# Relative-position bias for neighbourhood attention: one banded row per head in scratch, and a bias tile shared by both query tiles

A Trainium2 kernel in raw Bass, reviewed for correctness before it was run.

## The reference

~~~python
import jax, jax.numpy as jnp
from jax import lax
import numpy as np
D_MODEL = 1024
BATCH = 1
SEQ = 256
DEPTH = 2
GRID_W = 64
CTX_LEN = 256
NA_HEADS = 8
NA_HEAD_DIM = 64
NA_WIDTH = NA_HEADS * NA_HEAD_DIM
NA_KR_MAX = 8
NA_KC = 16
SC_WIDTH = D_MODEL - NA_WIDTH
SC_CONV_W = 3
IN_WIDTH = 3 * NA_WIDTH + 3 * SC_WIDTH
CONF_CONV_W = 31
N_EXPERTS = 16
N_GROUPS = 4
EXPERTS_PER_GROUP = N_EXPERTS // N_GROUPS
TOP_K = 2
EXPERT_FF = 512
N_EVEN = (DEPTH + 1) // 2
N_ODD = DEPTH // 2
EPS = 1e-6
kernel_name = "hybrid_natten_shortconv_conformer_grouped_moe_dit"
def rms_norm(x, g):
    xf = x.astype(jnp.float32)
    y = xf * lax.rsqrt(jnp.mean(xf * xf, axis=-1, keepdims=True) + EPS)
    return (y * g.astype(jnp.float32)).astype(x.dtype)
def layer_norm(x, g, b):
    xf = x.astype(jnp.float32)
    mu = jnp.mean(xf, axis=-1, keepdims=True)
    var = jnp.mean(jnp.square(xf - mu), axis=-1, keepdims=True)
    y = (xf - mu) * lax.rsqrt(var + EPS) * g.astype(jnp.float32) + b.astype(jnp.float32)
    return y.astype(x.dtype)
def modulate(h, shift, scale):
    return h * (1 + scale) + shift
def depthwise_conv(x, w):
    k, ch = w.shape
    return lax.conv_general_dilated(
        x, w[:, None, :].astype(x.dtype), window_strides=(1,),
        padding=[((k - 1) // 2, k // 2)],
        dimension_numbers=("NWC", "WIO", "NWC"), feature_group_count=ch)
def split_heads(t):
    return t.reshape(t.shape[0], t.shape[1], NA_HEADS, NA_HEAD_DIM)
def neighbourhood_attention(q, k, v, k_ctx, v_ctx, rpb):
    b, s, h, dh = q.shape
    rows = s // GRID_W
    kr = min(NA_KR_MAX, rows)
    scale = dh ** -0.5
    qg = q.reshape(b, rows, GRID_W, h, dh)
    kg = k.reshape(b, rows, GRID_W, h, dh)
    vg = v.reshape(b, rows, GRID_W, h, dh)
    cols = np.arange(GRID_W)
    col_start = np.clip(cols - NA_KC // 2, 0, GRID_W - NA_KC)
    col_idx = col_start[:, None] + np.arange(NA_KC)[None, :]
    dc = col_idx - cols[:, None] + (NA_KC - 1)
    rpb_c = rpb.astype(jnp.float32)[:, :, dc]
    def row_block(r):
        rs = jnp.clip(r - kr // 2, 0, rows - kr)
        q_r = lax.dynamic_index_in_dim(qg, r, axis=1, keepdims=False)
        k_rows = lax.dynamic_slice_in_dim(kg, rs, kr, axis=1)
        v_rows = lax.dynamic_slice_in_dim(vg, rs, kr, axis=1)
        k_nb = k_rows[:, :, col_idx]
        v_nb = v_rows[:, :, col_idx]
        dr = rs + jnp.arange(kr) - r + (NA_KR_MAX - 1)
        bias = jnp.transpose(rpb_c[:, dr], (0, 2, 1, 3))
        s_loc = jnp.einsum("bwhd,brwkhd->bhwrk", q_r, k_nb).astype(jnp.float32) * scale + bias[None]
        s_loc = s_loc.reshape(b, h, GRID_W, kr * NA_KC)
        s_ctx = jnp.einsum("bwhd,blhd->bhwl", q_r, k_ctx).astype(jnp.float32) * scale
        p = jax.nn.softmax(jnp.concatenate([s_loc, s_ctx], axis=-1), axis=-1).astype(v.dtype)
        p_loc = p[..., :kr * NA_KC].reshape(b, h, GRID_W, kr, NA_KC)
        p_ctx = p[..., kr * NA_KC:]
        return (jnp.einsum("bhwrk,brwkhd->bwhd", p_loc, v_nb)
                + jnp.einsum("bhwl,blhd->bwhd", p_ctx, v_ctx))
    out = lax.map(row_block, jnp.arange(rows))
    return jnp.transpose(out, (1, 0, 2, 3, 4)).reshape(b, s, h * dh)
def context_attention(q, k, v):
    b, l, h, dh = q.shape
    s = jnp.einsum("blhd,bmhd->bhlm", q, k).astype(jnp.float32) * dh ** -0.5
    p = jax.nn.softmax(s, axis=-1).astype(v.dtype)
    return jnp.einsum("bhlm,bmhd->blhd", p, v).reshape(b, l, h * dh)
SPLITS = [NA_WIDTH, 2 * NA_WIDTH, 3 * NA_WIDTH, 3 * NA_WIDTH + SC_WIDTH, 3 * NA_WIDTH + 2 * SC_WIDTH]
def even_mixer(hx, hc, w_in, rpb, conv_w, w_out, ctx_live):
    q, k, v, gb, gc, hb = jnp.split(hx @ w_in, SPLITS, axis=-1)
    if ctx_live:
        qc, k_c, v_c, gbc, gcc, hbc = jnp.split(hc @ w_in, SPLITS, axis=-1)
    else:
        k_c, v_c = jnp.split(hc @ w_in[:, NA_WIDTH:3 * NA_WIDTH], 2, axis=-1)
    k_c, v_c = split_heads(k_c), split_heads(v_c)
    a_x = neighbourhood_attention(split_heads(q), split_heads(k), split_heads(v), k_c, v_c, rpb)
    b_x = gb * depthwise_conv(gc * hb, conv_w)
    y_x = jnp.concatenate([a_x, b_x], axis=-1) @ w_out
    if not ctx_live:
        return y_x, None
    a_c = context_attention(split_heads(qc), k_c, v_c)
    b_c = gbc * depthwise_conv(gcc * hbc, conv_w)
    y_c = jnp.concatenate([a_c, b_c], axis=-1) @ w_out
    return y_x, y_c
def conformer_conv(h, pw1_w, pw1_b, dw_w, dw_b, ln_g, ln_b, pw2_w, pw2_b):
    a, g = jnp.split(h @ pw1_w + pw1_b, 2, axis=-1)
    u = a * jax.nn.sigmoid(g)
    u = depthwise_conv(u, dw_w) + dw_b
    u = jax.nn.silu(layer_norm(u, ln_g, ln_b))
    return u @ pw2_w + pw2_b
def route(t, router_w, router_b):
    n = t.shape[0]
    scores = jax.nn.sigmoid((t @ router_w).astype(jnp.float32))
    sel = (scores + router_b.astype(jnp.float32)).reshape(n, N_GROUPS, EXPERTS_PER_GROUP)
    grp_score = jnp.sum(lax.top_k(sel, TOP_K)[0], axis=-1)
    g_star = jnp.argmax(grp_score, axis=-1)
    in_grp = jnp.take_along_axis(sel, g_star[:, None, None], axis=1)[:, 0]
    _, loc = lax.top_k(in_grp, TOP_K)
    idx = g_star[:, None] * EXPERTS_PER_GROUP + loc
    w = jnp.take_along_axis(scores, idx, axis=-1)
    w = w / jnp.sum(w, axis=-1, keepdims=True)
    return jnp.sum(jax.nn.one_hot(idx, N_EXPERTS, dtype=jnp.float32) * w[..., None], axis=1)
def moe_ffn(h, router_w, router_b, w1, w3, w2):
    shape = h.shape
    t = h.reshape(-1, shape[-1])
    gates = route(t, router_w, router_b).astype(t.dtype)
    out = jnp.zeros_like(t)
    for e in range(N_EXPERTS):
        y = (jax.nn.silu(t @ w1[e]) * (t @ w3[e])) @ w2[e]
        out = out + gates[:, e:e + 1] * y
    return out.reshape(shape)
def setup_inputs(seed: int = 0) -> dict:
    key = jax.random.key(seed)
    ks = iter(jax.random.split(key, 32))
    nrm = lambda shape, s: jax.random.normal(next(ks), shape, jnp.float32) * s
    d = D_MODEL
    return {
        "x": nrm((BATCH, SEQ, d), 1.0),
        "c": nrm((BATCH, d), 1.0),
        "ctx": nrm((BATCH, CTX_LEN, d), 1.0),
        "c_ctx": nrm((d,), 1.0),
        "norm1_g": 1.0 + nrm((DEPTH, d), 0.02),
        "norm2_g": 1.0 + nrm((DEPTH, d), 0.02),
        "w_mod": nrm((DEPTH, d, 6 * d), 0.5 * d ** -0.5),
        "b_mod": nrm((DEPTH, 6 * d), 0.02),
        "na_w_in": nrm((N_EVEN, d, IN_WIDTH), d ** -0.5),
        "na_rpb": nrm((N_EVEN, NA_HEADS, 2 * NA_KR_MAX - 1, 2 * NA_KC - 1), 0.02),
        "sc_conv_w": nrm((N_EVEN, SC_CONV_W, SC_WIDTH), SC_CONV_W ** -0.5),
        "ab_w_out": nrm((N_EVEN, d, d), d ** -0.5),
        "cf_pw1_w": nrm((N_ODD, d, 2 * d), d ** -0.5),
        "cf_pw1_b": nrm((N_ODD, 2 * d), 0.02),
        "cf_dw_w": nrm((N_ODD, CONF_CONV_W, d), CONF_CONV_W ** -0.5),
        "cf_dw_b": nrm((N_ODD, d), 0.02),
        "cf_ln_g": 1.0 + nrm((N_ODD, d), 0.02),
        "cf_ln_b": nrm((N_ODD, d), 0.02),
        "cf_pw2_w": nrm((N_ODD, d, d), d ** -0.5),
        "cf_pw2_b": nrm((N_ODD, d), 0.02),
        "router_w": nrm((d, N_EXPERTS), d ** -0.5),
        "router_b": nrm((N_EXPERTS,), 0.01),
        "moe_w1": nrm((DEPTH, N_EXPERTS, d, EXPERT_FF), d ** -0.5),
        "moe_w3": nrm((DEPTH, N_EXPERTS, d, EXPERT_FF), d ** -0.5),
        "moe_w2": nrm((DEPTH, N_EXPERTS, EXPERT_FF, d), EXPERT_FF ** -0.5),
        "final_g": 1.0 + nrm((d,), 0.02),
    }
def reference(x, c, ctx, c_ctx, norm1_g, norm2_g, w_mod, b_mod, na_w_in, na_rpb, sc_conv_w,
              ab_w_out, cf_pw1_w, cf_pw1_b, cf_dw_w, cf_dw_b, cf_ln_g, cf_ln_b, cf_pw2_w,
              cf_pw2_b, router_w, router_b, moe_w1, moe_w3, moe_w2, final_g):
    silu_c = jax.nn.silu(c)
    silu_cc = jax.nn.silu(c_ctx)
    cs = ctx
    for i in range(DEPTH):
        j = i // 2
        even = i % 2 == 0
        ctx_live = any(m % 2 == 0 for m in range(i + 1, DEPTH))
        mx = (silu_c @ w_mod[i] + b_mod[i])[:, None, :]
        sh1, sc1, g1, sh2, sc2, g2 = jnp.split(mx, 6, axis=-1)
        hx = modulate(rms_norm(x, norm1_g[i]), sh1, sc1)
        if even or ctx_live:
            mc = silu_cc @ w_mod[i] + b_mod[i]
            csh1, csc1, cg1, csh2, csc2, cg2 = jnp.split(mc, 6, axis=-1)
            hc = modulate(rms_norm(cs, norm1_g[i]), csh1, csc1)
        if even:
            y_x, y_c = even_mixer(hx, hc, na_w_in[j], na_rpb[j], sc_conv_w[j], ab_w_out[j], ctx_live)
        else:
            conf = (cf_pw1_w[j], cf_pw1_b[j], cf_dw_w[j], cf_dw_b[j], cf_ln_g[j], cf_ln_b[j],
                    cf_pw2_w[j], cf_pw2_b[j])
            y_x = conformer_conv(hx, *conf)
            y_c = conformer_conv(hc, *conf) if ctx_live else None
        x = x + g1 * y_x
        x = x + g2 * moe_ffn(modulate(rms_norm(x, norm2_g[i]), sh2, sc2),
                             router_w, router_b, moe_w1[i], moe_w3[i], moe_w2[i])
        if ctx_live:
            cs = cs + cg1 * y_c
            cs = cs + cg2 * moe_ffn(modulate(rms_norm(cs, norm2_g[i]), csh2, csc2),
                                    router_w, router_b, moe_w1[i], moe_w3[i], moe_w2[i])
    return rms_norm(x, final_g)
_drawn_inputs = setup_inputs
def setup_inputs(seed=0):
    import zlib
    import numpy as np
    out = dict(_drawn_inputs(seed))
    spreads = {}
    factors = {'na_rpb': 64.0,
     'cf_pw1_b': 5.407,
     'cf_ln_g': 16.992,
     'cf_ln_b': 7.218,
     'cf_pw2_b': 13.894,
     'final_g': 8.093}
    for name, (base, spread) in spreads.items():
        noise = np.random.default_rng([zlib.crc32(name.encode()), seed]).standard_normal(out[name].shape)
        drawn = base * np.exp(spread * noise) if base else spread * noise
        out[name] = __import__('jax').numpy.asarray(drawn.astype(out[name].dtype))
    for name, factor in factors.items():
        out[name] = (out[name] * factor).astype(out[name].dtype)
    return out
~~~

## The kernel before

This version passed the check below.

Parts that the change does not touch are left out, as marked.

~~~python
from contextlib import ExitStack
from dataclasses import dataclass
import concourse.bass as bass
from concourse import mybir
F32 = mybir.dt.float32
F32R = mybir.dt.float32r
I32 = mybir.dt.int32
ALU = mybir.AluOpType
ACT = mybir.ActivationFunctionType
AX = mybir.AxisListType
P = 128
D = 1024
KC = D // P
SEQ = 256
CTX = 256
NT = SEQ // P
HALF = 512
GRID_W = 64
ROWS = SEQ // GRID_W
HEADS = 8
DH = 64
NA = HEADS * DH
KCOL = 16
SC = D - NA
TAPS = 31
PAD = (TAPS - 1) // 2
EXPERTS = 16
GROUPS = 4
PER_GROUP = EXPERTS // GROUPS
FF = 512
FC = FF // P
WIDE_ROW = 4 * P
EPS = 1e-6
UNIT = 1024
RAW = 8
SPL = 6
BLOCK = 256
DENSE = 2
RING = RAW + 2 * SPL
GATE1, SHIFT2, GAIN2, SPARE = 2, 3, 4, 5
LENT = tuple(RING + v for v in (SPARE, GATE1, GAIN2, SHIFT2))
MODS = 12
SUMMED = range(2, 5)
QUAD = 32
QW = D // 4
C_ID, C_TRI, C_ROW = 0, P, 2 * P
C_MASK = C_ROW + WIDE_ROW
C_PRIO = C_MASK + GRID_W
C_LOW = C_PRIO + GROUPS
C_OFF = C_LOW + PER_GROUP ** 2
C_STACK = C_OFF + PER_GROUP ** 2
C_KEY = C_STACK + QUAD
C_FULL = C_KEY + EXPERTS
C_N = C_FULL + EXPERTS
R_C, R_CC, R_G, R_B, R_CONV, R_PW1, R_DWB, R_LNG, R_LNB = 0, 8, 16, 24, 40, 52, 68, 76, 84
R_N = 92
R_EARLY = R_CONV
FIXED = (4, 8)
FIXED_KEY = (2.0 ** 17, 2.0 ** 16)
SHIFTS = 4
STEPS = (TAPS + SHIFTS - 1) // SHIFTS
REP = SEQ + SHIFTS * (STEPS - 1)
UPAD = SEQ + 32
BW, BY, BX, BT, BG = (0, 1), (2, 3), (4, 5), 6, 7
def first_stream():
# ... lines 66 to 71 left out
    def among(name_cols, mods_, before):
# ... lines 73 to 78 left out
        for i, u in enumerate(units):
            here = before(i + 1) - before(i)
            out.extend(m[:here])
            del m[:here]
            out.append(u)
        out.extend(m)
    mod(0)
# ... lines 86 to 102 left out
FIRST = first_stream()
SECOND = second_stream()
SECOND_U = len(FIRST)
MOD_AT = [base + i for base, stream in ((0, FIRST), (SECOND_U, SECOND)) for i, u in enumerate(stream) if by_tensor(u)]
# ... lines 107 to 110 left out
W_IN = sum(u[0] == "w" and u[1] == "in" for u in FIRST)
W_FIRST = sum(u[0] == "w" for u in FIRST)
W_SECOND = sum(u[0] == "w" for u in SECOND)
SECOND_W = W_FIRST
SECOND_AT = [SECOND_U + i for i, u in enumerate(SECOND) if not by_tensor(u)]
SLOTS = 64
CAP = {"D": 2 * SLOTS, "S": SLOTS, "P": SLOTS // 2}
SUBS = {"D": ((0, 0), (0, 1)), "S": ((0, 0), (0, 1)), "P": ((0, 0), (0, 1), (1, 0), (1, 1))}
SPREAD_AT = {"D": (4, 6), "S": (4, 6), "P": (3, 5, 7, 9)}
@dataclass(frozen=True)
class Item:
    kind: str
    places: tuple
    batch: int
# ... lines 125 to 127 left out
    def turns(self):
        return 2 if self.kind == "D" else 1
    @property
    def slot(self):
        return self.turn * SLOTS
    @property
    def subs(self):
        return SUBS[self.kind]
class Plan:
    def __init__(self, batches):
# ... lines 138 to 172 left out
D_, S_, P_ = CAP["D"], CAP["S"], CAP["P"]
MAIN = Plan([[("S", 0, (0,), (1,))],
# ... lines 175 to 179 left out
OVER = Plan([[("D", S_, (0,))],
# ... lines 181 to 186 left out
TURNS = max(MAIN.n_turns, OVER.n_turns)
BATCH_MAX = max(MAIN.batch_n + OVER.batch_n)
N_UNITS = MAIN.n_units
# ... lines 190 to 218 left out
SLOT, BEFORE, FILLED, FILLS = ring_plan()
SPILL_RING = SPL
class Pass:
    def __init__(self, L, i, sems, base):
        self.L, self.i, self.sems, self.base = L, i, sems, base
        self.plan = (MAIN, OVER)[i]
    def wait(self, eng, name, k):
        eng.wait_ge(self.sems[name], self.base * MAIN.total[name] + k)
    def sem(self, name):
        return self.sems[name]
# ... lines 229 to 242 left out
def program(nc, x, c, ctx, c_ctx, norm1_g, norm2_g, w_mod, b_mod, na_w_in, na_rpb, sc_conv_w, ab_w_out,
            cf_pw1_w, cf_pw1_b, cf_dw_w, cf_dw_b, cf_ln_g, cf_ln_b, cf_pw2_w, cf_pw2_b, router_w, router_b,
            moe_w1, moe_w3, moe_w2, final_g, consts, bias_scratch, mod_scratch, out):
    with ExitStack() as stack:
        def sb(name, shape, dt=F32):
            return stack.enter_context(nc.sbuf_tensor(name, shape, dt))
        def sem(name):
            return stack.enter_context(nc.semaphore(name))
        ring_at = nc.sbuf_base + 31 & ~31
        sb("ring", [P, RING, UNIT])
        mods_at = nc.sbuf_base
        mods = sb("mods", [P, 6 * D])
        assert mods_at == ring_at + RING * UNIT * 4
        xres = sb("xres", [P, NT, D])
        keep_at = nc.sbuf_base
# ... lines 258 to 262 left out
        gnr = sb("gnr", [P, 3, QW])
        cst = sb("cst", [P, C_N])
        ones = sb("ones", [P, P])
        cols = sb("cols", [P, R_N])
        wq = sb("wq", [P, D // QUAD, STEPS])
        rw = sb("rw", [P, KC, QUAD])
# ... lines 269 to 272 left out
        flag = sb("flag", [P, 2, EXPERTS + 1], I32)
        pair = sb("pair", [P, KC, QUAD])
        room = nc.sbuf_usable_end - nc.sbuf_base - 64
        arena = nc.sbuf_base + 31 & ~31
        sb("arena", [P, room // 4])
        def at(name, shape, kb, dt=F32, base=None):
            n = 4
            for s in shape[1:]:
                n *= s
            where = (arena if base is None else base) + int(kb * 1024)
            assert base is not None or int(kb * 1024) + n <= room, (name, kb, room)
            return nc.alloc_sbuf_tensor_at(name, shape, dt, offset=where)
        raw = at("slots", [P, RING + 6, UNIT], 0, base=ring_at)
        whi = at("whi", [P, SPL, UNIT], RAW * UNIT * 4 / 1024, F32R, base=ring_at)
        wlo = at("wlo", [P, SPL, UNIT], (RAW + SPL) * UNIT * 4 / 1024, F32R, base=ring_at)
        hThi = at("hThi", [P, 2, KC, SEQ], 0, F32R)
        hTlo = at("hTlo", [P, 2, KC, SEQ], 16, F32R)
        hx = at("hx", [P, NT, D], 32)
        hc = at("hc", [P, NT, D], 40)
        ctxt = at("ctxt", [P, NT, D], 52)
        early = at("early", [R_EARLY, P], 0)
        stage = at("stage", [R_N - R_EARLY, P], 48.5)
        early_rows = at("early_rows", [P, 2, QW], 20)
        smod = at("smod", [P, 2 * KC, 2], 68.5)
        xT = (at("xT", [P, KC, SEQ], 60), at("ctxT", [P, KC, SEQ], 0, base=mods_at))
        dwsort = at("dwsort", [STEPS, SHIFTS * D], 8)
        rpbt = at("rpbt", [HEADS * 7, P], 48)
        mod_acc = (at("mod_acc0", [P, D], 64.25), at("mod_acc1", [P, D], 68.65625))
        shrow = (at("shrow0", [P, P], 0), at("shrow1", [P, P], 24.25))
        kT = at("kT", [P, 4, SEQ + CTX], 32)
        vv = at("vv", [P, 4, NA], 40)
        khi = at("khi", [P, 4, SEQ + CTX], 8, F32R)
        klo = at("klo", [P, 4, SEQ + CTX], 24, F32R)
        qhi = at("qhi", [P, 4, SEQ], 48, F32R)
        qlo = at("qlo", [P, 4, SEQ], 0, F32R, base=keep_at)
        gcT = at("gcT", [P, 4, SEQ], 52)
        ghp = at("ghp", [P, 4, SEQ + 2], 56)
        cvT = at("cvT", [P, 4, SEQ], 60.25)
        catHi = at("catHi", [P, KC, SEQ], 64.5, F32R)
        catLo = at("catLo", [P, KC, SEQ], 0, F32R, base=mods_at)
        prob = at("prob", [P, 2, 512], 52)
        bias = at("bias", [P, HEADS, NT, SEQ], 2 * D * 4 / 1024, base=mods_at)
        probT = at("probT", [P, 4, 4, P], 32)
        gated = at("gated", [P, 4, SEQ], 64.5)
        smx = sb("smx", [P, 3, 2])
        ytmp = at("ytmp", [P, 2, BLOCK], 30.5)
        gain = at("gain", [P, NT, D], 0)
        htok = at("htok", [P, NT, D], 38)
        pick = at("pick", [P, NT, TURNS, 2, SLOTS], 8, F32R)
        xg = at("xg", [P, 2, KC, BATCH_MAX], 26)
        hthi = at("hthi", [P, NT, D], 0, F32R)
        htlo = at("htlo", [P, NT, D], 38, F32R)
        big = at("big", [P, NT, EXPERTS, EXPERTS], 69)
        order_of = at("order_of", [P, EXPERTS, EXPERTS], 48)
        gs = at("gs", [P, NT, EXPERTS], 49)
        wps = at("wps", [P, NT, EXPERTS], 49.125)
        silu = at("silu", [P, 2, 2 * P], 49.5)
        spread = at("spread", [P, 2, 2, SEQ], 51.5, F32R)
        hid = at("hid", [P, 2, 2 * P], 46)
        rt = at("rt", [P, 14, NT, EXPERTS], 55.5)
        pairs = at("pairs", [P, 2, NT * GROUPS, PER_GROUP ** 2], 58)
        hidT = at("hidT", [P, 2, 2 * P], 57.5)
        junk = (at("junk0", [P, NT, D], 40), at("junk1", [P, NT, D], 16))
# ... lines 336 to 357 left out
        ps = stack.enter_context(nc.psum_tensor("ps", [P, 8, HALF], F32))
        ident = cst[:, C_ID:C_ID + P]
        consts_in = sem("consts_in")
        early_in = sem("early_in")
# ... lines 362 to 402 left out
        rpb_set = sem("rpb_set")
        rpb_in = sem("rpb_in")
        rpb_out = sem("rpb_out")
        bias_in = [sem(f"bias_in{i}") for i in range(HEADS // 2)]
        bias_masked = sem("bias_masked")
        k_rounded = sem("k_rounded")
        k_rest = sem("k_rest")
        q_rest = sem("q_rest")
        scores = sem("scores")
        biased = sem("biased")
        exped = sem("exped")
        normed = sem("normed")
# ... lines 415 to 475 left out
        def _(eng):
            def free(key):
# ... lines 478 to 480 left out
                if prior[0] == "mods":
                    L = prior[1]
                    if prior[2] == SPARE:
                        eng.wait_ge(biased, 2 * HEADS)
                    elif prior[2] == GATE1:
                        eng.wait_ge(x_mixed, 8 * (L + 1))
# ... lines 487 to 514 left out
            def load_unit(p, u, expert):
                _, name, q, _ = u
                src = {"w1": moe_w1, "w3": moe_w3, "w2": moe_w2}[name][p.L, expert]
                dst = raw[:, p.slot(u), :]
                if name == "w2":
                    src = src[0, q * P:(q + 1) * P, :]
                else:
                    src = src[0].rearrange("(p k) n -> p (k n)", k=KC)[:, 2 * q * FF:(2 * q + 2) * FF]
                eng.dma_start(dst, src).then_inc(p.landing(u), 16)
            def expert_at(L, place, known):
                if place < len(FIXED):
                    return slice(FIXED[place], FIXED[place] + 1)
                if place not in known:
                    if len(known) == 0:
                        eng.wait_ge(flag_set, 2 * L + 1)
                    known[place] = eng.value_load(flag[0:1, L, place:place + 1], min_val=0, max_val=EXPERTS - 1)
                return bass.ds(known[place], 1)
            def load_experts(L):
                p, known = main_pass(L), {}
# ... lines 534 to 574 left out
        def _(eng):
            nc.gpsimd.memset(ones[:], 1.0).then_inc(ones_set, 1)
            nc.gpsimd.memset(rpbt[:], 0.0).then_inc(rpb_set, 1)
            nc.gpsimd.memset(pair[:], 0.0).then_inc(rows_clear, 1)
            nc.gpsimd.memset(bmr[:], 0.0).then_inc(rows_clear, 1)
            nc.gpsimd.memset(gnr[:], 0.0).then_inc(rows_clear, 1)
            nc.gpsimd.memset(rw[:], 0.0).then_inc(rows_clear, 1)
            eng.wait_ge(rows_clear, 4)
            def quads(tile):
                return tile[0:P:QUAD]
            eng.dma_start(quads(bmr[:, 0:4, :]), b_mod[0, 2 * D:6 * D].rearrange("(v q n) -> q v n", v=4, q=4)) \
               .then_inc(mod_bias_in, 16)
            for i, src in enumerate((norm2_g[0:1], norm1_g[1:2], norm2_g[1:2])):
                eng.dma_start(quads(gnr[:, i:i + 1, :]), src.rearrange("v (q n) -> q v n", q=4)).then_inc(mod_bias_in, 16)
            def mod_move(v):
                eng.wait_ge(mod_row, v - 1)
                eng.dma_start(mod_scratch[v].rearrange("(q n) -> q n", q=4),
                              mrow[0:P:QUAD, v % 2, :]).then_inc(mod_out[v % 2], 16)
            def mod_fill(v, dst):
                eng.wait_ge(mod_out[v % 2], 16 * (v // 2))
                eng.dma_start(dst, mod_scratch[v].partition_broadcast(P)).then_inc(mod_in[v % 4], 16)
            def gate_fill(v):
                eng.wait_ge(mod_out[v % 2], 16 * (v // 2))
                for half in range(2):
                    eng.dma_start(g2h[half * SLOTS:(half + 1) * SLOTS, :],
                                  mod_scratch[v, half * HALF:(half + 1) * HALF].partition_broadcast(SLOTS)).then_inc(g2_in, 16)
            eng.wait_ge(rpb_set, 1)
            for h in range(HEADS):
                eng.dma_start(rpbt[h * 7:(h + 1) * 7, 48:48 + 2 * KCOL - 1], na_rpb[0, h, 4:11, :]).then_inc(rpb_in, 16)
            eng.wait_ge(rpb_in, 16 * HEADS)
            eng.wait_ge(tensor_unit, 2 * KC)
            eng.dma_start(bias_scratch, rpbt[:].unsqueeze(1).broadcast_to([HEADS * 7, GRID_W, P])).then_inc(rpb_out, 16)
            def load_bias(h):
                for t in range(NT):
                    for half in range(2):
                        src = bass.AP(tensor=bias_scratch.tensor, offset=(h * 7 + 3 - 2 * t - half) * GRID_W * P + GRID_W - 1,
                                      ap=[[P - 1, GRID_W], [GRID_W * P, ROWS], [1, GRID_W]])
                        dst = bias[half * GRID_W:(half + 1) * GRID_W, h, t, :].rearrange("p (r c) -> p r c", r=ROWS)
                        eng.dma_start(dst, src).then_inc(bias_in[h // 2], 16)
            eng.dma_start(cst[:, P:], consts[:, P:]).then_inc(small_in, 16)
            eng.dma_start(rw[:, :, 0:EXPERTS], router_w.rearrange("(k p) n -> p k n", p=P)).then_inc(small_in, 16)
            eng.dma_start(rb[:], router_b.partition_broadcast(P)).then_inc(small_in, 16)
            eng.wait_ge(rpb_out, 16)
            for h in range(HEADS):
                load_bias(h)
            for v in range(2, 5):
                mod_move(v)
            eng.wait_ge(scores, 2 * HEADS)
            for v in range(2, 5):
                mod_fill(v, mods[:, v * D:(v + 1) * D])
            taps = dwsort[:].rearrange("j (g s c) -> j s g c", s=SHIFTS, c=QUAD)
            whole = TAPS // SHIFTS * SHIFTS
            by_step = cf_dw_w[0, 0:whole, :].rearrange("(j s) (g c) -> j s g c", s=SHIFTS, c=QUAD)
            by_tap = cf_dw_w[0].rearrange("t (g c) -> t g c", c=QUAD)
            for shift in range(SHIFTS):
                eng.dma_start(taps[0:STEPS - 1, shift], by_step[:, shift]).then_inc(taps_in, 16)
                tap = min(whole + shift, TAPS - 1)
                eng.dma_start(taps[STEPS - 1:STEPS, shift], by_tap[tap:tap + 1]).then_inc(taps_in, 16)
            mod_move(5)
            eng.dma_start(quads(bmr[:]), b_mod[1].rearrange("(v q n) -> q v n", v=6, q=4)).then_inc(mod_bias_in, 16)
            gate_fill(5)
            mod_move(6)
            def mod_next(v):
                mod_fill(v, mods[:, (v - 6) * D:(v - 5) * D])
            eng.wait_ge(h_set, 2)
            mod_move(7)
            mod_next(6)
            mod_next(7)
            eng.wait_ge(h_T, 13)
            eng.dma_start(pbB[:], cf_pw2_b[0].partition_broadcast(P)).then_inc(pw2b_in, 16)
            mod_move(8)
# ... lines 646 to 665 left out
        def _(eng):
            A = nc.scalar
# ... lines 668 to 695 left out
            A.activation(cols[:, 0:16], ps[:, 4, 0:16], ACT.Silu).then_inc(cols_set, 1)
            A.copy(cols[:, 16:R_EARLY], ps[:, 4, 16:R_EARLY]).then_inc(cols_set, 1)
            first_row = lambda r: r - R_EARLY
            for r, n, src in ((R_CONV, 12, sc_conv_w[0].rearrange("t (k p) -> (t k) p", p=P)),
                              (R_PW1, 16, cf_pw1_b[0].rearrange("(k p) -> k p", p=P)),
                              (R_DWB, 8, cf_dw_b[0].rearrange("(k p) -> k p", p=P)),
                              (R_LNG, 8, cf_ln_g[0].rearrange("(k p) -> k p", p=P)),
                              (R_LNB, 8, cf_ln_b[0].rearrange("(k p) -> k p", p=P))):
                eng.dma_start(stage[first_row(r):first_row(r) + n, :], src).then_inc(rows_in, 16)
            table(ACT.Sqrt)
            eng.wait_ge(tensor_unit, KC)
            A.copy(early_rows[:, 0, :], ps[:, 0, 0:QW]).then_inc(rows_copied, 1)
            eng.wait_ge(rows_T, 2)
            A.copy(cols[:, R_EARLY:R_N], ps[:, 5, 0:R_N - R_EARLY]).then_inc(cols_set, 1)
            eng.wait_ge(x_in, 16)
            for t in range(NT):
# ... lines 712 to 728 left out
            def early_affine(out, i, k):
                return A.activation(out, xT[i][:, k, :], ACT.Identity, bias=smod[:, k, i:i + 1], scale=smod[:, KC + k, i:i + 1])
            for k in range(KC + 1):
                if k < KC:
# ... lines 733 to 755 left out
            for n in range(4):
                if n == 0:
                    eng.wait_ge(rpb_out, 16)
                tile_done(eng, 12 + n)
                A.mul(qhi[:, n, :], ps[:, n % 4, 0:SEQ], float(DH) ** -0.5).then_inc(proj_taken, 1)
# ... lines 761 to 768 left out
            def exp_of(n):
                eng.wait_ge(biased, n + 1)
                if n >= 2:
                    eng.wait_ge(prob_T, n - 1)
# ... lines 773 to 889 left out
            def conv_out(ch):
                eng.wait_ge(diag_used, ch + 1)
                bias_of = cols[:, R_DWB + ch:R_DWB + ch + 1]
                A.activation(cT[:, ch, :], ps[:, ch, 0:SEQ], ACT.Identity, bias=bias_of).then_inc(conv_set, 1)
                A.activation(cs[:, ch, 1, :], ps[:, ch, 0:SEQ], ACT.Square, bias=bias_of).then_inc(conv_set, 1)
            for j in range(4):
                for m in range(2):
# ... lines 897 to 900 left out
                    A.activation(sg[:, ch % 2, :], ps[:, ch, SEQ:2 * SEQ], ACT.Sigmoid,
                                 bias=cols[:, R_PW1 + 8 + ch:R_PW1 + 9 + ch]).then_inc(proj_taken, 1)
                round_second(4 * (j + 1) + 6)
                if j:
# ... lines 905 to 913 left out
            for q in range(4):
                eng.wait_ge(centred, 2 + q)
                for ch in (2 * q, 2 * q + 1):
                    A.activation(sT[:, ch, :], cT[:, ch, :], ACT.Silu, bias=cols[:, R_LNB + ch:R_LNB + ch + 1],
                                 scale=cols[:, R_LNG + ch:R_LNG + ch + 1]).then_inc(s_act, 1)
                eng.wait_ge(s_act, 2 * q + 2)
# ... lines 920 to 926 left out
        def _(eng):
            V = nc.vector
# ... lines 929 to 934 left out
                eng.wait_ge(w_rounded, n + 1)
                V.tensor_tensor(wlo[:, n % SPL, :], raw_unit(u), whi[:, n % SPL, :], ALU.subtract).then_inc(unit_done, 1)
            todo = [u for u, unit in enumerate(FIRST) if not by_tensor(unit)]
            nw = [0]
            def mod_add(u):
                _, v, k = FIRST[u]
                unit_in(eng, u)
                acc = mod_acc[v % 2]
                if u == FIRST.index(("mod", SUMMED[0], 0)):
                    eng.wait_ge(early_rest, 2 * KC)
                if k == 0 and v > SUMMED[1]:
                    eng.wait_ge(mod_summed, v - SUMMED[1])
                if k == 0:
                    V.tensor_scalar(acc[:], raw_unit(u), pair[:, k, 0:1], None, ALU.mult).then_inc(unit_done, 1)
                else:
                    eng.wait_ge(unit_done, done_count(FIRST.index(("mod", v, k - 1))))
                    V.scalar_tensor_tensor(out=acc[:], in0=raw_unit(u), scalar=pair[:, k, 0:1], in1=acc[:],
                                           op0=ALU.mult, op1=ALU.add).then_inc(unit_done, 1)
            def mask_bias(h):
                if h == 0:
                    eng.wait_ge(small_in, 48)
                eng.wait_ge(bias_in[h // 2], 128)
                full = bias[:, h].rearrange("p t (r c) -> p (t r) c", r=ROWS)
                mask = cst[:, C_MASK:C_MASK + GRID_W].unsqueeze(1).broadcast_to([P, NT * ROWS, GRID_W])
                V.tensor_tensor(full, full, mask, ALU.add).then_inc(bias_masked, 1)
            def upto(k):
                while nw[0] < k:
                    if FIRST[todo[0]][0] == "mod":
                        mod_add(todo.pop(0))
                        continue
                    for h in MASK_AT.get(nw[0], ()):
                        mask_bias(h)
                    rest_dense(todo.pop(0), nw[0])
                    nw[0] += 1
                    if nw[0] - 1 in SUM_AFTER:
                        mod_sum(SUM_AFTER[nw[0] - 1])
            def mod_sum(v):
                bank = mod_bank(v)
                if v in SUMMED:
                    eng.wait_ge(mod_summed, v - SUMMED[0] + 1)
                else:
                    eng.wait_ge(tensor_unit, KC * (v + 1 - len(SUMMED)))
                eng.wait_ge(mod_bias_in, 16 * (4 if v < 6 else 5))
                if v >= 4:
                    eng.wait_ge(mod_out[v % 2], 16 * (v // 2 - 1))
# ... lines 980 to 995 left out
            def shift_step(L, i):
# ... lines 997 to 999 left out
                elif i == 1:
                    V.tensor_copy(shrow[L][:], ps[:, SHIFT_BANK, 2 * P:2 * P + 1].broadcast_to([P, P])).then_inc(shift_vec, 1)
                else:
                    V.tensor_copy(shlog[:], ps[:, SHIFT_BANK, 3 * P:3 * P + EXPERTS]).then_inc(shift_vec, 1)
# ... lines 1004 to 1009 left out
            def modulated(dst, t, shift):
                V.scalar_tensor_tensor(out=dst[:, t, :], in0=dst[:, t, :], scalar=stat[:, 0, t:t + 1], in1=shift,
                                       op0=ALU.mult, op1=ALU.add).then_inc(h_set, 1)
            def scaled(src, dst, t, i):
                V.tensor_scalar(dst[:, t, :], src[:, t, :], stat[:, 0, i:i + 1], None, ALU.mult).then_inc(x_normed, 1)
            mean_eps(2, 2)
            inv_root(1, 2)
# ... lines 1017 to 1027 left out
            for b in range(2):
                half = ps[:, 2, 2 * b * P:2 * (b + 1) * P].rearrange("p (h q r) -> p q h r", h=2, q=4)[:, :, :, 0:2]
                link(V.tensor_tensor(smod[:, b * KC:(b + 1) * KC, :].rearrange("p (q h) s -> p q h s", h=2), half,
                                     cols[:, R_B + b * KC:R_B + (b + 1) * KC].rearrange("p (q h) -> p q h", h=2).unsqueeze(3)
                                     .broadcast_to([P, 4, 2, 2]), ALU.add))
            V.scalar_tensor_tensor(out=smod[:, KC:2 * KC, :], in0=smod[:, KC:2 * KC, :], scalar=1.0,
                                   in1=cols[:, R_G:R_G + KC].unsqueeze(2).broadcast_to([P, KC, 2]), op0=ALU.add, op1=ALU.mult) \
             .then_inc(early_cols, 1)
            eng.wait_ge(early_cols, 3)
# ... lines 1037 to 1056 left out
            for n in range(4):
                eng.wait_ge(proj_taken, 12 + n + 1)
                V.scalar_tensor_tensor(out=qlo[:, n, :], in0=ps[:, n % 4, 0:SEQ], scalar=float(DH) ** -0.5, in1=qhi[:, n, :],
                                       op0=ALU.mult, op1=ALU.subtract).then_inc(q_rest, 1)
                if n == 1:
                    upto(16)
            eng.wait_ge(cols_set, 3)
            eng.wait_ge(small_in, 48)
            link(V.memset(ghp[:, :, 0:1], 0.0))
            link(V.memset(ghp[:, :, SEQ + 1:SEQ + 2], 0.0))
            for n in range(4):
                if n % 2 == 0:
                    upto(20 + n)
                tile_done(eng, 20 + n)
                eng.wait_ge(proj_taken, 16 + n + 1)
                V.tensor_tensor(ghp[:, n, 1:SEQ + 1], ps[:, n % 4, 0:SEQ], gcT[:, n, :], ALU.mult).then_inc(proj_vec, 1)
            def bias_of(n):
                h, t = 2 * (n // 4) + n % 2, n // 2 % 2
                eng.wait_ge(scores, n + 1)
                eng.wait_ge(bias_masked, h + 1)
                local = ps[:, 4 + n % 2, 0:SEQ]
                link(V.tensor_tensor(local, local, bias[:, h, t, :], ALU.add))
                V.tensor_reduce(smx[:, 0, n % 2:n % 2 + 1], ps[:, 4 + n % 2, :], AX.X, ALU.max, negate=True).then_inc(biased, 1)
            def normalised(n):
                eng.wait_ge(exped, n + 1)
                link(V.reciprocal(smx[:, 2, n % 2:n % 2 + 1], smx[:, 1, n % 2:n % 2 + 1]))
                V.tensor_scalar(prob[:, n % 2, :], prob[:, n % 2, :], smx[:, 2, n % 2:n % 2 + 1], None, ALU.mult).then_inc(normed, 1)
            bias_of(0)
            bias_of(1)
            upto(24)
            for n in range(4):
                if 1 <= n <= 2:
                    normalised(n - 1)
                eng.wait_ge(proj_vec, n + 1)
                for tap in range(3):
                    w = cols[:, R_CONV + 4 * tap + n:R_CONV + 4 * tap + n + 1]
                    src = ghp[:, n, tap:tap + SEQ]
                    if tap == 0:
                        link(V.tensor_scalar(cvT[:, n, :], src, w, None, ALU.mult))
                    else:
                        link(V.scalar_tensor_tensor(out=cvT[:, n, :], in0=src, scalar=w, in1=cvT[:, n, :], op0=ALU.mult, op1=ALU.add))
            for n in range(5):
                if n < 4:
# ... lines 1100 to 1118 left out
            V.tensor_tensor(catLo[:, 3, :], ps[:, 3, 0:SEQ], catHi[:, 3, :], ALU.subtract).then_inc(a_rest, 1)
            def mix(n, base, gate, tmp, extra=None):
                blk, t = n // 2, n % 2
                cols_ = slice(blk * BLOCK, (blk + 1) * BLOCK)
                tile_done(eng, base + n)
                src = ps[:, (OUT_BANKS[n] if extra is None else n % 4), 0:BLOCK]
                if extra is not None:
                    link(V.tensor_tensor(tmp[:, n % 2, :], src, extra[:, cols_], ALU.add))
                    src = tmp[:, n % 2, :]
                link(V.tensor_tensor(tmp[:, n % 2, :], src, gate[:, cols_], ALU.mult))
                V.tensor_tensor(xres[:, t, cols_], xres[:, t, cols_], tmp[:, n % 2, :], ALU.add).then_inc(x_mixed, 1)
            g1 = mods[:, 2 * D:3 * D]
# ... lines 1131 to 1144 left out
            def experts(L):
# ... lines 1146 to 1169 left out
                eng.wait_ge(small_in, 48)
                link(V.tensor_tensor(r(SEL), sco, rb[:].unsqueeze(1).broadcast_to([P, NT, EXPERTS]), ALU.add))
                sel = rt[:, SEL].rearrange("p t (g e) -> p (t g) e", e=PER_GROUP)
                full = [P, NT * GROUPS, PER_GROUP, PER_GROUP]
                s_i = sel.unsqueeze(3).broadcast_to(full)
                s_j = sel.unsqueeze(2).broadcast_to(full)
                q0, q1 = pairs[:, 0], pairs[:, 1]
                wide = [P, NT * GROUPS, PER_GROUP ** 2]
                off = cst[:, C_OFF:C_OFF + PER_GROUP ** 2].unsqueeze(1).broadcast_to(wide)
                low = cst[:, C_LOW:C_LOW + PER_GROUP ** 2].unsqueeze(1).broadcast_to(wide)
                gsc = rt[:, RANK].rearrange("p t n -> p (t n)")[:, 0:NT * GROUPS].rearrange("p (t g) -> p t g", t=NT)
                prio = cst[:, C_PRIO:C_PRIO + GROUPS].unsqueeze(1).broadcast_to([P, NT, GROUPS])
                link(V.tensor_tensor(by_pair(q0), s_i, s_j, ALU.add))
                link(V.tensor_tensor(q0, q0, off, ALU.add))
                link(V.tensor_reduce(rt[:, RANK].rearrange("p t n -> p (t n)")[:, 0:NT * GROUPS], q0, AX.X, ALU.max))
                link(V.tensor_reduce(r(EQ, 1), gsc, AX.X, ALU.max))
                link(V.tensor_tensor(r(W4, GROUPS), gsc, r(EQ, 1).broadcast_to([P, NT, GROUPS]), ALU.is_equal))
                link(V.tensor_tensor(r(W4, GROUPS), r(W4, GROUPS), prio, ALU.mult))
                link(V.tensor_reduce(r(EQ, 1), r(W4, GROUPS), AX.X, ALU.max))
                link(V.tensor_tensor(r(ONE, GROUPS), r(W4, GROUPS), r(EQ, 1).broadcast_to([P, NT, GROUPS]), ALU.is_equal))
                link(V.tensor_tensor(by_pair(q1), s_j, s_i, ALU.is_ge))
                link(V.tensor_tensor(q1, q1, low, ALU.mult))
# ... lines 1192 to 1194 left out
                link(V.tensor_scalar(r(GSEL), r(T1), 1.5, None, ALU.is_lt))
                one_b = rt[:, ONE, :, 0:GROUPS].unsqueeze(3).broadcast_to([P, NT, GROUPS, PER_GROUP])
                V.tensor_tensor(grp(GSEL), grp(GSEL), one_b, ALU.mult).then_inc(chosen, 1)
                modulated_by_step(1)
# ... lines 1199 to 1205 left out
                link(V.scalar_tensor_tensor(out=r(POS), in0=cnt.rearrange("p (t n) -> p t n", t=NT), scalar=1.0,
                                            in1=r(GSEL), op0=ALU.add, op1=ALU.mult))
                def mark(p, i, of, half):
                    m, n = p.plan.marks[i]
                    it = p.plan.items[m]
# ... lines 1211 to 1224 left out
                    V.tensor_tensor(dst, slot_no.unsqueeze(1).broadcast_to(shape), at_.unsqueeze(3).broadcast_to(shape), ALU.is_equal) \
                     .then_inc(p.sem("picked"), 1)
                def mark_from(p, i, half):
                    for i in range(i, len(p.plan.marks)):
                        mark(p, i, wps, half)
# ... lines 1230 to 1238 left out
                V.tensor_copy(flag[:, L, 0:EXPERTS], rt[:, W4, 0, :]).then_inc(flag_set, 1)
                def sorted_of(dst, src):
                    link(V.tensor_tensor(big[:], order_of[:].unsqueeze(1).broadcast_to(both), src.unsqueeze(2).broadcast_to(both), ALU.mult))
                    link(V.tensor_reduce(dst, big[:], AX.X, ALU.add))
# ... lines 1243 to 1373 left out
            for q in range(4):
                V.tensor_tensor(cT[:, 2 * q:2 * q + 2, :], cT[:, 2 * q:2 * q + 2, :],
                                vB[:].unsqueeze(1).broadcast_to(wide), ALU.mult).then_inc(centred, 1)
            for q in range(4):
                eng.wait_ge(s_rounded, q + 1)
# ... lines 1379 to 1403 left out
        def _(eng):
            T = nc.tensor
# ... lines 1406 to 1429 left out
            eng.wait_ge(early_in, 16 * 4)
            T.transpose(ps[:, 4, 0:R_EARLY], early[:], cst[0:R_EARLY, C_ID:C_ID + R_EARLY]).then_inc(rows_T, 1)
            def warm(n):
                for _ in range(n):
# ... lines 1434 to 1438 left out
            eng.wait_ge(rows_in, 16 * 5)
            T.transpose(ps[:, 5, 0:R_N - R_EARLY], stage[:], cst[0:R_N - R_EARLY, C_ID:C_ID + R_N - R_EARLY]).then_inc(rows_T, 1)
            warm(WARM[0])
            eng.wait_ge(cols_set, 3)
# ... lines 1443 to 1648 left out
            nw[0] += DENSE
            def after_mix(base, x0):
                def free(n):
                    if n - base >= 4:
                        eng.wait_ge(x_mixed, x0 + n - base - 3)
                return free
            for i in range(3):
# ... lines 1656 to 1938 left out
PART_BANKS = (BG, BT)
SHIFT_BANK = 6
WARM = (14, 16)
GAINS = (4, 7, 10)
SUM_AFTER = {13: 2, 21: 3}
MASK_AT = {8: (0, 1, 2), 9: (3, 4), 10: (5,), 12: (6,), 14: (7,)}
def mod_bank(v):
    return 6 + v % 2 if v < 7 else BX[v % 2]
OUT_BANKS = [4, 5, 2, 3, 0, 1, 2, 3]
PROJ = {"out": 28, "pw1": 36, "pw2": 36 + 16}
def tile_ends():
    out, tiles, units = [], 0, 0
    for per, blocks in ((2, 2), (4, 2), (2, 2), (2, 2), (2, 2), (2, 2), (2, 4), (2, 8), (2, 4)):
        for _ in range(blocks):
# ... lines 1953 to 1955 left out
            for i in range(per - 1):
                tiles += 1
                out.append(("proj", tiles))
            out.append(("w_used", units))
    return out
TILE_END = tile_ends()
_INS = ["x", "c", "ctx", "c_ctx", "norm1_g", "norm2_g", "w_mod", "b_mod", "na_w_in", "na_rpb", "sc_conv_w", "ab_w_out",
        "cf_pw1_w", "cf_pw1_b", "cf_dw_w", "cf_dw_b", "cf_ln_g", "cf_ln_b", "cf_pw2_w", "cf_pw2_b", "router_w",
        "router_b", "moe_w1", "moe_w3", "moe_w2", "final_g"]
def shape_constants():
# ... lines 1966 to 1969 left out
    k[:, C_ROW:C_ROW + WIDE_ROW] = np.arange(WIDE_ROW)
    q = np.arange(GRID_W)
    start = np.clip(q - KCOL // 2, 0, GRID_W - KCOL)
    inside = (q[None, :] >= start[:, None]) & (q[None, :] < start[:, None] + KCOL)
    k[:, C_MASK:C_MASK + GRID_W] = np.tile(np.where(inside, 0.0, -1e30), (2, 1))
    k[:, C_PRIO:C_PRIO + GROUPS] = GROUPS - np.arange(GROUPS)
    i, j = np.divmod(np.arange(PER_GROUP ** 2), PER_GROUP)
    k[:, C_KEY:C_KEY + EXPERTS] = EXPERTS - 1 - np.arange(EXPERTS)
    for it in MAIN.items:
        for place in it.places:
            k[:, C_FULL + place] = EXPERTS * CAP[it.kind] + EXPERTS - 0.5
    for place, expert in enumerate(FIXED):
        k[:, C_KEY + expert] += FIXED_KEY[place]
        k[:, C_FULL + place] += FIXED_KEY[place]
    k[:, C_STACK:C_STACK + QUAD] = np.tile(np.eye(QUAD), (P // QUAD, 1))
    k[:, C_LOW:C_LOW + PER_GROUP ** 2] = j < i
    k[:, C_OFF:C_OFF + PER_GROUP ** 2] = np.where(i == j, -1e30, 0.0)
    return k
def kernel(**inputs):
    import numpy as np
    import concourse.bacc as bacc
    from concourse.bass_utils import run_bass_kernel_spmd
    nc = bacc.Bacc("TRN2", target_bir_lowering=False, num_devices=1)
    arrays, args = {}, []
    for name in _INS:
        a = np.ascontiguousarray(inputs[name])
        arrays[f"in_{name}"] = a
        args.append(nc.dram_tensor(f"in_{name}", a.shape, mybir.dt.from_np(a.dtype), kind="ExternalInput").ap())
    arrays["in_consts"] = shape_constants()
    args.append(nc.dram_tensor("in_consts", [P, C_N], F32, kind="ExternalInput").ap())
    args.append(nc.dram_tensor("bias_scratch", [HEADS * 7, GRID_W, P], F32, kind="Internal").ap())
    args.append(nc.dram_tensor("mod_scratch", [MODS, D], F32, kind="Internal").ap())
    args.append(nc.dram_tensor("out_0", [1, SEQ, D], F32, kind="ExternalOutput").ap())
    program(nc, *args)
    r = run_bass_kernel_spmd(nc, [arrays], core_ids=[0])
    return r.results[0]["out_0"]
~~~

## The change

The bias of each head is laid out as a single 512-element row in which the seven row offsets sit 64 columns apart. One skewed read per half then yields six adjacent 64-column blocks, and the two query tiles read overlapping 256-column windows of them. This replaces eight table loads with one and cuts the bias loads from four per head to two. It also shrinks the bias tile from 16 KiB to 12 KiB per partition and gives the scratch writes 2 KiB runs. Staging offsets, semaphore counts and the refill of the modulation slots follow the new layout.

~~~diff
--- before.py
+++ after.py
@@ -16,8 +16,11 @@
 NT = SEQ // P
 HALF = 512
 GRID_W = 64
 ROWS = SEQ // GRID_W
+OFFS = 2 * ROWS - 1
+NEAR = OFFS - 1
+BAND = 8 * GRID_W
 HEADS = 8
 DH = 64
 NA = HEADS * DH
 KCOL = 16
@@ -290,14 +293,14 @@
         hx = at("hx", [P, NT, D], 32)
         hc = at("hc", [P, NT, D], 40)
         ctxt = at("ctxt", [P, NT, D], 52)
         early = at("early", [R_EARLY, P], 0)
-        stage = at("stage", [R_N - R_EARLY, P], 48.5)
+        stage = at("stage", [R_N - R_EARLY, P], 50)
         early_rows = at("early_rows", [P, 2, QW], 20)
         smod = at("smod", [P, 2 * KC, 2], 68.5)
         xT = (at("xT", [P, KC, SEQ], 60), at("ctxT", [P, KC, SEQ], 0, base=mods_at))
         dwsort = at("dwsort", [STEPS, SHIFTS * D], 8)
-        rpbt = at("rpbt", [HEADS * 7, P], 48)
+        rpbt = at("rpbt", [HEADS, BAND], 48)
         mod_acc = (at("mod_acc0", [P, D], 64.25), at("mod_acc1", [P, D], 68.65625))
         shrow = (at("shrow0", [P, P], 0), at("shrow1", [P, P], 24.25))
         kT = at("kT", [P, 4, SEQ + CTX], 32)
         vv = at("vv", [P, 4, NA], 40)
@@ -310,9 +313,9 @@
         cvT = at("cvT", [P, 4, SEQ], 60.25)
         catHi = at("catHi", [P, KC, SEQ], 64.5, F32R)
         catLo = at("catLo", [P, KC, SEQ], 0, F32R, base=mods_at)
         prob = at("prob", [P, 2, 512], 52)
-        bias = at("bias", [P, HEADS, NT, SEQ], 2 * D * 4 / 1024, base=mods_at)
+        bias = at("bias", [P, HEADS, NEAR * GRID_W], 2 * D * 4 / 1024, base=mods_at)
         probT = at("probT", [P, 4, 4, P], 32)
         gated = at("gated", [P, 4, SEQ], 64.5)
         smx = sb("smx", [P, 3, 2])
         ytmp = at("ytmp", [P, 2, BLOCK], 30.5)
@@ -598,20 +601,18 @@
                 for half in range(2):
                     eng.dma_start(g2h[half * SLOTS:(half + 1) * SLOTS, :],
                                   mod_scratch[v, half * HALF:(half + 1) * HALF].partition_broadcast(SLOTS)).then_inc(g2_in, 16)
             eng.wait_ge(rpb_set, 1)
-            for h in range(HEADS):
-                eng.dma_start(rpbt[h * 7:(h + 1) * 7, 48:48 + 2 * KCOL - 1], na_rpb[0, h, 4:11, :]).then_inc(rpb_in, 16)
-            eng.wait_ge(rpb_in, 16 * HEADS)
+            bands = rpbt[:, GRID_W - KCOL:GRID_W - KCOL + OFFS * GRID_W].rearrange("h (r c) -> h r c", r=OFFS)[:, :, 0:2 * KCOL - 1]
+            eng.dma_start(bands, na_rpb[0, :, 4:4 + OFFS, :]).then_inc(rpb_in, 16)
+            eng.wait_ge(rpb_in, 16)
             eng.wait_ge(tensor_unit, 2 * KC)
-            eng.dma_start(bias_scratch, rpbt[:].unsqueeze(1).broadcast_to([HEADS * 7, GRID_W, P])).then_inc(rpb_out, 16)
+            eng.dma_start(bias_scratch, rpbt[:].unsqueeze(1).broadcast_to([HEADS, GRID_W, BAND])).then_inc(rpb_out, 16)
             def load_bias(h):
-                for t in range(NT):
-                    for half in range(2):
-                        src = bass.AP(tensor=bias_scratch.tensor, offset=(h * 7 + 3 - 2 * t - half) * GRID_W * P + GRID_W - 1,
-                                      ap=[[P - 1, GRID_W], [GRID_W * P, ROWS], [1, GRID_W]])
-                        dst = bias[half * GRID_W:(half + 1) * GRID_W, h, t, :].rearrange("p (r c) -> p r c", r=ROWS)
-                        eng.dma_start(dst, src).then_inc(bias_in[h // 2], 16)
+                for half in range(2):
+                    src = bass.AP(tensor=bias_scratch.tensor, offset=h * GRID_W * BAND + (1 - half) * GRID_W + GRID_W - 1,
+                                  ap=[[BAND - 1, GRID_W], [1, NEAR * GRID_W]])
+                    eng.dma_start(bias[half * GRID_W:(half + 1) * GRID_W, h, :], src).then_inc(bias_in[h // 2], 16)
             eng.dma_start(cst[:, P:], consts[:, P:]).then_inc(small_in, 16)
             eng.dma_start(rw[:, :, 0:EXPERTS], router_w.rearrange("(k p) n -> p k n", p=P)).then_inc(small_in, 16)
             eng.dma_start(rb[:], router_b.partition_broadcast(P)).then_inc(small_in, 16)
             eng.wait_ge(rpb_out, 16)
@@ -620,8 +621,10 @@
             for v in range(2, 5):
                 mod_move(v)
             eng.wait_ge(scores, 2 * HEADS)
             for v in range(2, 5):
+                if v == 4:
+                    eng.wait_ge(biased, 2 * HEADS)
                 mod_fill(v, mods[:, v * D:(v + 1) * D])
             taps = dwsort[:].rearrange("j (g s c) -> j s g c", s=SHIFTS, c=QUAD)
             whole = TAPS // SHIFTS * SHIFTS
             by_step = cf_dw_w[0, 0:whole, :].rearrange("(j s) (g c) -> j s g c", s=SHIFTS, c=QUAD)
@@ -952,11 +955,11 @@
                                            op0=ALU.mult, op1=ALU.add).then_inc(unit_done, 1)
             def mask_bias(h):
                 if h == 0:
                     eng.wait_ge(small_in, 48)
-                eng.wait_ge(bias_in[h // 2], 128)
-                full = bias[:, h].rearrange("p t (r c) -> p (t r) c", r=ROWS)
-                mask = cst[:, C_MASK:C_MASK + GRID_W].unsqueeze(1).broadcast_to([P, NT * ROWS, GRID_W])
+                eng.wait_ge(bias_in[h // 2], 64)
+                full = bias[:, h].rearrange("p (r c) -> p r c", r=NEAR)
+                mask = cst[:, C_MASK:C_MASK + GRID_W].unsqueeze(1).broadcast_to([P, NEAR, GRID_W])
                 V.tensor_tensor(full, full, mask, ALU.add).then_inc(bias_masked, 1)
             def upto(k):
                 while nw[0] < k:
                     if FIRST[todo[0]][0] == "mod":
@@ -1074,9 +1077,9 @@
                 h, t = 2 * (n // 4) + n % 2, n // 2 % 2
                 eng.wait_ge(scores, n + 1)
                 eng.wait_ge(bias_masked, h + 1)
                 local = ps[:, 4 + n % 2, 0:SEQ]
-                link(V.tensor_tensor(local, local, bias[:, h, t, :], ALU.add))
+                link(V.tensor_tensor(local, local, bias[:, h, 2 * (1 - t) * GRID_W:2 * (1 - t) * GRID_W + SEQ], ALU.add))
                 V.tensor_reduce(smx[:, 0, n % 2:n % 2 + 1], ps[:, 4 + n % 2, :], AX.X, ALU.max, negate=True).then_inc(biased, 1)
             def normalised(n):
                 eng.wait_ge(exped, n + 1)
                 link(V.reciprocal(smx[:, 2, n % 2:n % 2 + 1], smx[:, 1, n % 2:n % 2 + 1]))
@@ -1996,9 +1999,9 @@
         arrays[f"in_{name}"] = a
         args.append(nc.dram_tensor(f"in_{name}", a.shape, mybir.dt.from_np(a.dtype), kind="ExternalInput").ap())
     arrays["in_consts"] = shape_constants()
     args.append(nc.dram_tensor("in_consts", [P, C_N], F32, kind="ExternalInput").ap())
-    args.append(nc.dram_tensor("bias_scratch", [HEADS * 7, GRID_W, P], F32, kind="Internal").ap())
+    args.append(nc.dram_tensor("bias_scratch", [HEADS, GRID_W, BAND], F32, kind="Internal").ap())
     args.append(nc.dram_tensor("mod_scratch", [MODS, D], F32, kind="Internal").ap())
     args.append(nc.dram_tensor("out_0", [1, SEQ, D], F32, kind="ExternalOutput").ap())
     program(nc, *args)
     r = run_bass_kernel_spmd(nc, [arrays], core_ids=[0])
~~~

## The check

The check is the build for the chip, then a run in the instruction-level simulator with its race detector on. The run must end, and the outputs must be finite and agree with the reference within bounds. The ways it can end:

A. it passes
B. a data race: two accesses to the same memory (SBUF, PSUM or DRAM) that nothing orders, a PSUM bank conflict among them
C. a semaphore race: a wait that different increments can meet, or an increment or clear that is not ordered with a wait and can change what the wait sees
D. deadlock or hang: instructions wait on each other for ever, whether the build finds the cycle, the simulator stops, or the run times out
E. NaN or inf turns up in an output or on the way
F. wrong values: finite, but they differ from the reference by more than the check allows
G. a read of memory that was never written or still holds another tile's data, or an access out of bounds
H. the build refuses the kernel: no space, an operand or instruction that the hardware rules do not allow, or a check of the builder such as low-precision accumulation
I. the chip stops the program with an error

## The review, before the run

**Refilling `mods` while bias is still read (highest risk).** The bias tile starts at `mods[2D]`, and head h now occupies floats 384h to 384h+383.
- Slot 2 (0–1023) holds heads 0–2. Slot 3 (1024–2047) holds heads 2–5. Slot 4 (2048–3071) holds heads 5–7.
- The GpSimd queue waits `scores >= 16`. Scores alternate between banks 4 and 5, so score 15 implies that step 13 was consumed, and so `biased >= 14`.
- Head 5 is last read at n=11, so fills 2 and 3 are ordered by the same chain that protected heads 0–5 before.
- Heads 6 and 7 are read until n=14 and n=15. Fill 4 now needs more, and `if v == 4: eng.wait_ge(biased, 2 * HEADS)` supplies it. The reduce that raises `biased` follows the linked add that reads bias.
- Slot 5 no longer holds bias. The load into SPARE still waits `biased`, which is now merely conservative.

**Deadlock from the new wait.** `biased` reaches 16 once scores are complete and DVE runs `bias_of(15)`. Moves 2–4 are issued before the wait. Later GpSimd work (tap loads, `mod_move(5)`, the second `b_mod` load) was already behind `scores >= 16`. A cycle would need DVE to require one of these before `bias_of(15)`. The shown waits of `mod_sum` need the fifth `mod_bias_in` only for v ≥ 6. Part of the attention loop is not shown, so a little doubt remains.

**Band indices.** `bands` covers columns 48–495 of 512, as 7 blocks of 64 with 31 filled. So B[48+64k+j] = rpb[4+k, j].
- The skewed read gives partition p, index i the row p, column m = 64(1−half)+63−p+i.
- m runs from 0 (half 1, p 63, i 0) to 510 (half 0, p 0, i 383), so it never leaves its 512-wide row.
- The last address for head 7 is 229376+32703 = 262079, below 262144.
- The consumer adds 128(1−t)+64r+c. The block is then 3−2t−half+r and the offset inside it is j = 15+c−p, as in the reference with rs=0.
- Allowed columns satisfy |c−p| ≤ 15, so j stays in 0–30. Outside the window the value may be a neighbouring block's entry, but it is finite and disappears under −1e30.

**Mask and windows.** The mask repeats over six 64-column blocks. Window starts are 128 (t=0) and 0 (t=1), both multiples of 64, so columns stay aligned. The larger window ends at 384, the tile width. Operand shapes are [P,6,64] and [P,256].

**Semaphore counts.**
- `rpb_in`: one DMA, wait 16.
- `rpb_out`: one DMA, wait 16.
- `bias_in[h // 2]`: two heads × two halves × 16 = 64, and the wait is 64. This is the full total, so no partial count can satisfy it.

**SBUF overlap.** `rpbt` grows to 2 KiB at 48–50 KiB, and `stage` moves to 50–50.5. `hc` ends at 48 and `ctxt` starts at 52.
- Both lie under `qhi` (48–52). ACT waits `rpb_out` before its first `qhi` write, and waited `rows_T >= 2` much earlier, so both old readers are done.
- About twenty allocation lines are hidden. An early tile at 49–50.5 would be a hazard, but the visible early tiles leave that range free.

**Uninitialised data.** `rpbt` is memset whole, ordered by `rpb_set` before the band DMA. All 8×64×512 scratch elements are written before any bias read. The read DMAs write all 384 columns on both 64-partition halves.

**DMA legality.** The band DMA is [8,7,31] on both sides with a contiguous last dimension. The scratch store repeats its source with step 0, as before, and names each destination element once. Partitions come from dim 0. Bias loads are 64 partitions of 1536-byte runs.

**Numerics.** Unmasked sums use the same operands as before, and masked entries still round to −1e30.

Least trust: the refill of slot 4, because the packing moved the live heads into it. The added wait closes that.

A 90%, B 4%, C 1%, D 2%, E 0.5%, F 1%, G 0.5%, H 1%, I 0%.

Forecast: A.

## The result

The version passed the check. It also gave the right result on a Trainium2 chip.

## Which parts matter

Each of these was run through the same check:

- the change without its part at lines 602 to 624 (from `for h in range(HEADS):`) of the kernel before: was refused by the build ("IndexError: slice (Some(7), Some(14), None) for dimension 0 is out of range [0, 8] for [8, 512] /   line 2006, in kernel: program(nc, *args) /   line 577, in program: @block.gpsimd")
- the change without its part at lines 956 to 958 (from `eng.wait_ge(bias_in[h // 2], 128)`) of the kernel before: was refused by the build ("ValueError: Input dims and shape must have the same length. input_dims = [["p"], ["t"], ["r", "c"]], input_shape = [128, 384] /   line 929, in program: @block.vector /   line 1056, in _: upto(14)")

## Why

**Refill of `mods` against the last bias reads.** The bias tile starts at float 2D of `mods`, and head h now takes floats 384h to 384h+383 of it.
- Slot 4 therefore holds the end of head 5 and all of heads 6 and 7. Before, slot 4 held heads 4 and 5, and heads 6 and 7 lay in slot 5.
- With `h, t = 2 * (n // 4) + n % 2, n // 2 % 2`, heads 4 and 5 are last read at n=10 and n=11, and heads 6 and 7 at n=14 and n=15.
- In the GpSimd code, `eng.wait_ge(scores, 2 * HEADS)` stands before all three fills. Scores are written before DVE consumes them, so this wait alone does not cover the last steps.
- The new `eng.wait_ge(biased, 2 * HEADS)` stands before fill 4. In `bias_of`, `biased` rises on the reduce after the linked add that reads `bias`, so 16 means every bias read is done.
- Slots 2 and 3 hold nothing beyond head 5, so they need no more than the old slot 4 needed.

Without that wait, fill 4 and the reads at n=14 and n=15 would have nothing visible between them, which would be a data race unless omitted code, such as whatever raises `mod_row`, ordered them. Not run.

**The new wait cannot close a cycle in what is printed.** The waiter is the GpSimd queue, after moves 2–4 and fills 2 and 3. The holder is DVE at `bias_of(15)`. The visible `mod_sum` waits for v=4 and v=5 need, from GpSimd, moves 2 and 3 and the first four `mod_bias_in` loads, all of which come earlier in GpSimd order. The run ended.

**The band.** A row holds rpb[4+k, j] at column 48+64k+j. The skewed read puts column 64(1−half)+63−p+i of row p at index i.
- With i = 128(1−t)+64r+c, this gives k = 3−2t−half+r and j = 15+c−p. These are the reference's `dr` less 4 and `dc`, since `rs` is 0 for four rows.
- Columns read run from 0 to 510 of 512, and the last address is 262079 of 262144.
- Entries outside the window may come from a neighbouring block, but they are finite and receive −1e30.

The windows start at 128 for t=0 and 0 for t=1. Swapping them would give every query row the wrong offsets and so wrong values. Not run.

**Counts.** `bias_in[h // 2]` gets 2 heads × 2 halves × 16 = 64, and the wait asks for 64. The old 128 could never be reached. The wait on `rpb_in` drops to 16 with its single DMA.

**Staging.** `rpbt` now fills 48–50 KiB, so `stage` at 48.5 would have lain inside it, and the move to 50 removes that. `qhi` overlies both, but its first write comes after the wait on `rpb_out`, when the table has been read. ACT waited for `rows_T` 2 earlier still.

**What the runs settle.** Both reduced versions were refused by the build: one on the old seven-row index into an eight-row table, the other on a mask view with a dimension that no longer exists. They show that these parts must change together with the shapes. They do not isolate the fill 4 wait, the `stage` move or the window order. The TensorE waits before each score, and part of the attention loop, are left out above, so the exact head start of `scores` over `biased` is inferred from the alternating banks.

## On a chip

The chip run also came out right, so what stays open is timing: one good run does not prove that every interleaving is ordered. The Trainium skill's page "DMA: Bandwidth & Descriptors" says DMAs on the same queue are not ordered and that only the full semaphore count means all data has landed. The code meets this by waiting for the full counts on `rpb_in`, `rpb_out` and `bias_in`.

## The review in hindsight

The forecast was right. The deciding step was recomputing which heads lie in each `mods` slot after the packing: "Heads 6 and 7 are read until n=14 and n=15. Fill 4 now needs more". Matching that to the added wait closed a place where a smaller tile made an older wait insufficient by itself. Expanding the skewed address to k = 3−2t−half+r and j = 15+c−p closed wrong values in the same way.

One link was inferred rather than read: "score 15 implies that step 13 was consumed". The TensorE waits behind it are left out above, and the review stated the step without marking it as inference. The conclusion for slots 2 and 3 does not hang on it, because the earlier version already refilled heads 4 and 5 behind the same wait and passed.

## What to carry to other kernels

When a tile that borrows another tile's memory is repacked, recompute which live data lies under each later refill, even if the tile shrinks: the last-read pieces can move into a slot whose old wait was too weak. When DMAs are merged, multiply out the increments again and wait for the full total, since a partial count does not tell which bytes have landed. For a skewed read of a banded table, write the address as block and offset, compare both with the reference, and check the extreme partitions against the row length.
